# A change to a kernel

A Trainium2 kernel in raw Bass. Each change is traced through the code before it is run; then its result is given, and at the end why.

## The inputs

From the reference program:

~~~python
D_MODEL = 1024
BATCH = 1
SEQ = 512
DEPTH = 2
DEC_BATCH = 8
DEC_SEQ = 4
PAST_LEN = 4096
PAGE_SIZE = 128
N_A_LAYERS = DEPTH // 2
N_B_LAYERS = DEPTH - N_A_LAYERS
CONV_WIDTH = 31
D_FF = 4 * D_MODEL
N_HEADS = 8
QK_NOPE_DIM = 128
QK_ROPE_DIM = 64
V_HEAD_DIM = 128
Q_LORA = 768
KV_LORA = 256
ROPE_BASE = 10000.0
Q_BLOCK = 128
RMS_EPS = 1e-6
LN_EPS = 1e-5
ATTN_SCALE = (QK_NOPE_DIM + QK_ROPE_DIM) ** -0.5
kernel_name = 'yoco_conformer_conv_mla_decoder_step'
_drawn_inputs = setup_inputs
def setup_inputs(seed: int = 0) -> dict:
    key = jax.random.key(seed)
    ks = iter(jax.random.split(key, 40))
    f32 = jnp.float32
    n_pages = PAST_LEN // PAGE_SIZE
    n_used = DEC_BATCH * n_pages
    n_phys = (n_used * 5) // 4
    def nrm(shape, scale):
        return jax.random.normal(next(ks), shape, f32) * scale
    def gain(shape):
        return 1.0 + nrm(shape, 0.05)
    na, nbl = N_A_LAYERS, N_B_LAYERS
    d = D_MODEL
    page_table = jax.random.permutation(next(ks), n_phys)[:n_used].reshape(DEC_BATCH, n_pages).astype(jnp.int32)
    return {
        'x_prompt': nrm((BATCH, SEQ, d), 1.0),
        'x_sample': nrm((DEC_BATCH, DEC_SEQ, d), 1.0),
        'state_conv': nrm((na, DEC_BATCH, CONV_WIDTH - 1, d), 0.5),
        'cache_ckv': nrm((n_phys, PAGE_SIZE, KV_LORA), 1.0),
        'cache_kpe': nrm((n_phys, PAGE_SIZE, QK_ROPE_DIM), 1.0),
        'page_table': page_table,
        'g_mix': gain((DEPTH, d)),
        'g_ffn': gain((DEPTH, d)),
        'w_up': nrm((DEPTH, d, D_FF), d ** -0.5),
        'w_down': nrm((DEPTH, D_FF, d), 0.5 * D_FF ** -0.5),
        'w_pw1': nrm((na, d, 2 * d), d ** -0.5),
        'b_pw1': nrm((na, 2 * d), 0.02),
        'w_dw': nrm((na, CONV_WIDTH, d), CONV_WIDTH ** -0.5),
        'b_dw': nrm((na, d), 0.02),
        'g_cln': gain((na, d)),
        'b_cln': nrm((na, d), 0.02),
        'w_pw2': nrm((na, d, d), d ** -0.5),
        'b_pw2': nrm((na, d), 0.02),
        'g_kv_in': gain((d,)),
        'w_dkv': nrm((d, KV_LORA), d ** -0.5),
        'g_ckv': gain((KV_LORA,)),
        'w_kr': nrm((d, QK_ROPE_DIM), d ** -0.5),
        'w_uk': nrm((KV_LORA, N_HEADS, QK_NOPE_DIM), KV_LORA ** -0.5),
        'w_uv': nrm((KV_LORA, N_HEADS, V_HEAD_DIM), KV_LORA ** -0.5),
        'w_dq': nrm((nbl, d, Q_LORA), d ** -0.5),
        'g_q': gain((nbl, Q_LORA)),
        'w_uq': nrm((nbl, Q_LORA, N_HEADS * QK_NOPE_DIM), Q_LORA ** -0.5),
        'w_qr': nrm((nbl, Q_LORA, N_HEADS * QK_ROPE_DIM), Q_LORA ** -0.5),
        'w_o': nrm((nbl, N_HEADS * V_HEAD_DIM, d), (N_HEADS * V_HEAD_DIM) ** -0.5),
        'g_final': gain((d,)),
    }
def setup_inputs(seed=0):
    import zlib
    import numpy as np
    out = dict(_drawn_inputs(seed))
    spreads = {}
    factors = {'cache_ckv': 2.77,
     'cache_kpe': 5.254,
     'b_pw1': 2.716,
     'b_cln': 4.382,
     'b_pw2': 2.711,
     'g_q': 8.0}
    for name, (base, spread) in spreads.items():
        noise = np.random.default_rng([zlib.crc32(name.encode()), seed]).standard_normal(out[name].shape)
        drawn = base * np.exp(spread * noise) if base else spread * noise
        out[name] = __import__('jax').numpy.asarray(drawn.astype(out[name].dtype))
    for name, factor in factors.items():
        out[name] = (out[name] * factor).astype(out[name].dtype)
    return out
~~~

## The kernel

This version passes the check below. Parts that the changes do not touch are left out, as marked.

~~~python
from contextlib import ExitStack
import concourse.bass as bass
import numpy as np
from concourse import mybir
F32 = mybir.dt.float32
F32R = mybir.dt.float32r
I32 = mybir.dt.int32
ALU = mybir.AluOpType
ACT = mybir.ActivationFunctionType
AX = mybir.AxisListType
P = 128
D = 1024
DC = D // P
NP = 512
NB, NT = 8, 4
NS = NB * NT
T = NP + NS
HALF = T // 2
KH = DC // 2
# ... lines 20 to 22 left out
FB = FF // D
PAIRS = (FB - 1) * DC // 2
TAPS = 31
HIST = TAPS - 1
SB = 32
GROUPS = P // SB
PE_TAPS = 28
# ... lines 30 to 36 stand in the diff
QC, KC = QL // P, KL // P
PAST, PAGE = 4096, 128
PAGES = PAST // PAGE
RPC = 8
CK = P * RPC
CPS = PAST // CK
# ... lines 43 to 45 left out
SETS = 4
SK = CK // 2
NSC = NCH // 2
SPB = CPS // 2
# ... lines 50 to 55 left out
VEC, at = {}, 0
# ... lines 57 to 62 left out
CON, at = {}, 0
# ... lines 64 to 68 left out
    def __init__(self, eng, sem, lag=0, n=0):
        self.eng, self.sem, self.n = eng, sem, n - lag
# ... lines 71 to 78 left out
    units, blocks = [], []
    def block(name, n, k, cols, dmas=1):
# ... lines 81 to 127 left out
        x.after = None if held[x.place] is None else max(held[x.place:x.place + wide])
# ... lines 129 to 140 left out
def decoder_program(nc, xT, hist, vecs, cons, rope_tab, rows0, page_table, cache_ckv, cache_kpe, w_pw1, w_pw2, w_up, w_down,
                    w_dkv, w_kr, w_dq, w_uq, w_qr, w_uk, w_ukT, w_uv, w_o,
                    o_y, o_convp, o_convs, o_ckv, o_kpe):
    units, blocks = plan()
# ... lines 145 to 157 left out
    with ExitStack() as ctx:
        def sb(name, shape, dt=F32, to=ctx):
            return to.enter_context(nc.sbuf_tensor(name, shape, dt))
        def sem(name):
            return ctx.enter_context(nc.semaphore(name))
# ... lines 163 to 165 left out
        wh, wl = sb("wh", [P, 2, D], F32R), sb("wl", [P, 2, D], F32R)
        t0, t1 = sb("t0", [P, T]), sb("t1", [P, T])
        sq = sb("sq", [P, 2, T])
        acc = sb("acc", [P, T])
        rstd = sb("rstd", [P, T])
        vec, con = sb("vec", [P, NVEC]), sb("con", [P, NCON])
        qs = sb("qs", [P, KC + 2, NB, NS])
        eps = sb("eps", [P, 3])
# ... lines 174 to 178 left out
        ps = ctx.enter_context(nc.psum_tensor("ps", [P, 8, 512], F32))
        first_half = ExitStack()
        xh = sb("xh", [P, DC, T], F32R, first_half)
# ... lines 182 to 184 left out
        xl = sb("xl", [P, DC, T], F32R, first_half)
# ... lines 186 to 199 left out
        mean, acc2 = sb("mean", [P, T], F32, conv_mem), sb("acc2", [P, T], F32, conv_mem)
        invd = sb("invd", [P, P], F32, conv_mem)
        sm, var, rs = sb("sm", [P, 5, 2], F32, conv_mem), sb("var", [P, 5], F32, conv_mem), sb("rs", [P, 5], F32, conv_mem)
# ... lines 203 to 245 left out
        yo = sb("yo", [P, DC, T], F32, last_mem)
        last_mem.close()
        s_vec, s_con, s_hist, s_idx, s_att = (sem(n) for n in ("s_vec", "s_con", "s_hist", "s_idx", "s_att"))
        s_x = [sem(f"s_x{i}") for i in range(4)]
        w_in = [sem("w_in0"), sem("w_in1")]
        w_hi, w_lo = sem("w_hi"), sem("w_lo")
        mm, freed = sem("mm"), sem("freed")
        src, hi, lo = sem("src"), sem("hi"), sem("lo")
        t_in, t_sum, t_hi, t_lo = sem("t_in"), sem("t_sum"), sem("t_hi"), sem("t_lo")
        w_sum_dve, w_sum_pool = sem("w_sum_dve"), sem("w_sum_pool")
        u_copy, u_first, u_read = sem("u_copy"), sem("u_first"), sem("u_read")
        sq_src, sq_out, sq_used = sem("sq_src"), sem("sq_out"), sem("sq_used")
        sum_mm, root, recip = sem("sum_mm"), sem("root"), sem("recip")
        setup = sem("setup")
        dve_at, act_at, pool_at = sem("dve_at"), sem("act_at"), sem("pool_at")
        gate_in, gate = sem("gate_in"), sem("gate")
        u_out = sem("u_out")
        diag_out, conv_mm, conv_used = sem("diag_out"), sem("conv_mm"), sem("conv_used")
        part_act, part_dve, fold_mm = sem("part_act"), sem("part_dve"), sem("fold_mm")
        half_sum, half_mm, mean_out = sem("half_sum"), sem("half_mm"), sem("mean_out")
        stat_in, mean_mm, small_mm, var_out, rs_out, rs_mm = (
            sem(n) for n in ("stat_in", "mean_mm", "small_mm", "var_out", "rs_out", "rs_mm"))
        y_in = sem("y_in")
# ... lines 269 to 280 left out
        ko_mm, ko_out = sem("ko_mm"), sem("ko_out")
        n_mm, n_max, n_exp, n_pt, n_out = (sem(n) for n in ("n_mm", "n_max", "n_exp", "n_pt", "n_out"))
        zeros = sem("zeros")
        e_in, e_diff, e_exp, e_wn, e_fold, e_mm, e_out = (
# ... lines 285 to 290 stand in the diff
        ident4 = con[:, CON["ident4"]:CON["ident4"] + SB]
        ident32 = ident4[0:NS, :]
        def V(name, c=0):
            return vec[:, VEC[name] + c:VEC[name] + c + 1]
# ... lines 295 to 298 left out
            return nat[:, m - 2, :] if 2 <= m < CB - 1 else (nat0, nat1, nat6)[min(m, 2)][:, :]
        def rotaries(j):
            m = j % CB
            return kp[:, m - 2, :] if 2 <= m < CB - 1 else (kp0, kp1, kp6)[min(m, 2)][:, :]
# ... lines 303 to 311 stand in the diff
            return ps[:, (near, near + 1, 6, 2 - near, 4, 5, 7)[i], 0:HALF]
        act_of = ((mh, ml), (mh2, ml2))
        wsum = wuv[:, :, :, :].rearrange("p c h m -> p (c h m)").rearrange("p (s k m) -> p s k m", s=4, k=KH)
        S1, S2, S3, S4 = range(4)
        T1, T2, T3, T4N = range(4)
        def f32(ap):
            return ap.bitcast(F32)
        RING = (0, 1, 2, 7)
        SUMS = ps[:, 6:8, 0:HALF]
        def conv_bank(c):
            return 4 if c < DC - 1 else 0
        blocks5 = [slice(j * P, (j + 1) * P) for j in range(4)] + [slice(T - P, T)]
        RSTD = ps[:, 4:6, :].rearrange("p a b -> p (a b)")[:, 0:T]
# ... lines 325 to 328 left out
        TOFF = [0, 4 * P, 7 * P, 9 * P]
        TW = [4 * P, 3 * P, 2 * P, P]
# ... lines 331 to 334 left out
        def weight(w, u):
            un = units[u]
            at = un.place * KH * P
            return w[:, :, :].rearrange("p a b -> p (a b)")[:, at:at + un.nk * un.m].rearrange("p (c m) -> p c m", c=un.nk)
        def weight_raw(u):
            un = units[u]
            if un.kind == "uk":
                return wuk[:, :, un.n, :]
            if un.kind == "uv":
                return wuv[:, :, 2 * un.n:2 * un.n + 2, :].rearrange("p c h m -> p c (h m)")
            if un.kind == "sum":
                return wsum[:, un.c, :, :]
            b = blocks[un.block]
            place = raw[:, un.block % 2, 0:b["k"] * b["cols"]].rearrange("p (c m) -> p c m", c=b["k"])
            return place[:, un.k0:un.k0 + un.nk, un.col:un.col + P]
# ... lines 350 to 353 left out
        NORMS = [DC, DC, DC, DC, KC, QC, DC, DC]
# ... lines 355 to 360 left out
        def _(sp):
# ... lines 362 to 388 left out
            sp.dma_start(vec[:, :], vecs).then_inc(s_vec, 16)
            load(0)
            for i in range(4):
                sp.dma_start(x[:, 2 * i:2 * i + 2, :], xT[:, 2 * i:2 * i + 2, :]).then_inc(s_x[i], 16)
            sp.dma_start(con[:, :], cons).then_inc(s_con, 16)
# ... lines 394 to 396 left out
            sp.dma_start(pt[:, :], page_table).then_inc(s_idx, 16)
            sp.dma_start(r0[:, :], rows0).then_inc(s_idx, 16)
            for n in range(2, MB[0] + FB * DC - 2):
                if n == units[U_PW2].block + 2:
                    sp.wait_ge(state_out, 2)
                    sp.dma_start(o_convp, sc[:, :, :]).then_inc(s_out, 16)
                    sp.dma_start(o_convs, ss_[:, :, :, :]).then_inc(s_out, 16)
                load(n)
            sp.wait_ge(s_out, 32)
            sp.wait_ge(mm, LD[0] - 4)
            sp.dma_start(rope[:, :, :], rope_tab).then_inc(s_att, 16)
            sp.dma_start(wuk[:, :, :, :], w_uk.rearrange("(c p) h d -> p c h d", p=P)).then_inc(s_att, 16)
            load(MB[0] + FB * DC - 2)
            sp.dma_start(wuv[:, :, :, :], w_uv.rearrange("(c p) h v -> p c h v", p=P)).then_inc(s_att, 16)
            sp.dma_start(wukT[:, :, :], w_ukT).then_inc(s_att, 16)
            load(MB[0] + FB * DC - 1)
            for n in range(MB[0] + FB * DC, units[U_WO].block):
                if blocks[n]["name"] == "qr" and blocks[n]["n"] == 0:
                    sp.wait_ge(src, FB * DC + 3)
                    sp.dma_start(o_ckv, kv[:, 0:KC, :]).then_inc(s_out, 16)
                    sp.dma_start(o_kpe, kv[0:ROPE, KC, :]).then_inc(s_out, 16)
                load(n)
            for n in range(units[U_WO].block, len(blocks)):
                load(n)
            for c in range(DC - YP):
                if c < YP:
                    sp.wait_ge(y_out2, c + 1)
                    sp.dma_start(o_y[:, DC - YP + c, :], yo[:, DC - YP + c, :]).then_inc(s_out, 16)
                sp.wait_ge(y_out, c + 1)
                sp.dma_start(o_y[:, c, :], yo[:, c, :]).then_inc(s_out, 16)
            sp.wait_ge(s_out, 64 + 16 * DC)
        @block.gpsimd
        def _(pool):
            pf = nc.gpsimd
            def low(u):
                pool.wait_ge(w_hi, u + 1)
                pf.tensor_tensor(weight(wl, u), weight_raw(u), f32(weight(wh, u)), ALU.subtract).then_inc(w_lo, 1)
            def third_sum(layer, q):
                n = MB[layer] + DC // 2 + 2 * q
                pool.wait_ge(w_in[n % 2], blocks[n]["landed"])
                if q > 0:
                    pool.wait_ge(w_lo, LU[layer] + (q - 1) * PAIR + FACTORS)
                a11, a12, a21, a22 = pair_raw(layer, q)
                pf.tensor_tensor(wsum[:, S3, :, :], a11, a21, ALU.subtract).then_inc(w_sum_pool, 1)
            def fourth_sum(layer, q):
                pool.wait_ge(w_sum_dve, 2 * (layer * PAIRS + q) + 2)
                a11, a12, a21, a22 = pair_raw(layer, q)
                pf.tensor_tensor(wsum[:, S4, :, :], a12, wsum[:, S2, :, :], ALU.subtract).then_inc(w_sum_pool, 1)
            def mlp(layer):
# ... lines 446 to 448 left out
                for q in range(PAIRS):
                    u = LU[layer] + q * PAIR
                    low(u)
                    low(u + 1)
                    fourth_sum(layer, q)
                    for j in range(2, PAIR):
                        low(u + j)
                    if q + 1 < PAIRS:
                        third_sum(layer, q + 1)
                for j in range(DC):
                    low(LD[layer] + j)
            def diagonals(c):
                pool.wait_ge(s_con, 16)
                if c >= 2:
                    pool.wait_ge(conv_mm, c - 1)
                w = vec[:, VEC["w_dw"] + c * TAPS:VEC["w_dw"] + c * TAPS + PE_TAPS]
# ... lines 465 to 471 stand in the diff
            pool.wait_ge(diag_out, 1)
            pool.wait_ge(w_lo, 4)
            pf.memset(qs[64:128, KC, :, :], 0.0).then_inc(zeros, 1)
            pool.wait_ge(zeros, 1)
            pf.memset(qs[0:64, KC + 1, :, :], 0.0).then_inc(zeros, 1)
            pool.wait_ge(zeros, 2)
            pool.wait_ge(s_idx, 32)
            for k in range(CPS):
                pf.tensor_scalar(rows[:, :, k], pt[:, :], float(PAGE // RPC), None, ALU.mult).then_inc(pool_at, 1)
            pool.wait_ge(pool_at, CPS)
            for b in range(NB):
                pf.tensor_tensor(rows[:, b, :], rows[:, b, :], r0[:, :], ALU.add).then_inc(pool_at, 1)
# ... lines 484 to 494 left out
            def gather(j):
                if j >= CB:
                    pool.wait_ge(ko_mm, 1 + (j - CB) // 2 + 1)
                at = rows[:, j // CPS, j % CPS:j % CPS + 1]
# ... lines 499 to 512 left out
            pf.memset(fold_new[:, :, :], 0.0).then_inc(zeros, 1)
            pool.wait_ge(zeros, 3)
            pf.memset(e_g[:, SETS, :, 0], -BIG).then_inc(zeros, 1)
            pool.wait_ge(zeros, 4)
            pf.memset(e_g[:, SETS, :, 1], 0.0).then_inc(zeros, 1)
            pool.wait_ge(zeros, 5)
            low(U_WO)
            low(U_WO + 1)
            pool.wait_ge(pv_mm, NH)
            for j in range(4, NCH):
                gather(j)
            for u in range(U_WO + 2, ML[1]):
# ... lines 525 to 530 stand in the diff
        def _(act):
            af = nc.scalar
            src_, lo_sq, root_in = Seq(act, src), Seq(act, sq_used, 2), Seq(act, sum_mm)
            sq_in, gate_ = Seq(act, sq_src), Seq(act, gate_in)
            own = Seq(act, act_at)
            def load_roots():
                af.activation(eps[:, 2:3], eps[:, 0:1], ACT.Sqrt).then_inc(act_at, 1)
                own()
            def high(u):
                un = units[u]
                if un.kind == "sum":
# ... lines 542 to 551 left out
                af.activation(weight(wh, u), weight_raw(u), ACT.Copy).then_inc(w_hi, 1)
# ... lines 553 to 555 left out
            def split_hi(dst, a, scale=1.0):
                af.activation(dst, a, ACT.Copy, scale=scale).then_inc(hi, 1)
            nsq = [0]
            def square(a):
                lo_sq()
                af.activation(sq[:, nsq[0] % 2, :], a, ACT.Square).then_inc(sq_out, 1)
                nsq[0] += 1
            def root_of(dim, e=0, to=None):
                root_in()
                af.activation(halves(to or rstd[:, :]), SUMS, ACT.Sqrt, bias=eps[:, e:e + 1],
                              scale=1.0 / dim).then_inc(root, 1)
            def rotate(u):
                for k in range(4):
                    to, of = slice(32 * k, 32 * k + 32), slice(32 * (k ^ 1), 32 * (k ^ 1) + 32)
                    a = t0[of, :] if u == U_KR else ps[of, 2 * (u % 2):2 * (u % 2) + 2, 0:HALF]
                    af.activation(t1[to, :] if u == U_KR else halves(t1[to, :]), a, ACT.Copy).then_inc(rot, 1)
            def squares_after(c):
                for k in STAT_AFTER.get(c, ()):
                    sq_in()
                    square(v[:, k, :])
            def partial(c):
                act.wait_ge(conv_mm, c + 1)
                if c > 0:
                    act.wait_ge(fold_mm, c)
                for i in range(2):
                    af.activation(vst[:, i, :], ps[:, conv_bank(c) + i, :], ACT.Copy).then_inc(part_act, 1)
# ... lines 582 to 594 left out
            act.wait_ge(s_con, 16)
            for c in range(DC):
# ... lines 597 to 600 left out
                af.activation(t1[:, :], t1[:, :], ACT.Sigmoid, bias=V("b_pw1", DC + c)).then_inc(gate, 1)
                if c == DC - 1:
                    act.wait_ge(u_out, 2 * DC)
                    af.activation(ss_[:, :, :, :].rearrange("p c b t -> p (c b) t"),
                                  exs[:, :, :, NT:NT + HIST].rearrange("p c b t -> p (c b) t"), ACT.Copy).then_inc(state_out, 1)
                    af.activation(sc[:, :, :], ext[:, :, NP:NP + HIST], ACT.Copy).then_inc(state_out, 1)
                if c > 0:
# ... lines 608 to 615 stand in the diff
            af.activation(rs[:, :], var[:, :], ACT.Sqrt, bias=eps[:, 1:2], scale=1.0).then_inc(root, 1)
            y_ = Seq(act, y_in)
            for c in range(DC):
                y_()
                t = (t0, t1)[c % 2][:, :]
                af.activation(t, t, ACT.Silu, bias=V("b_cln", c), scale=V("g_cln", c)).then_inc(act_at, 1)
                own()
                split_hi(mh[:, c, :], t)
            def new_x(u, dst, g):
                ahead(u)
                c = units[u].n
                act.wait_ge(freed, units[u].done)
# ... lines 628 to 631 left out
            def scaled_x(layer, g, k):
# ... lines 633 to 635 left out
                for e in range(2):
                    c = k + e * KH
                    af.activation(bb[:, k % 2, e, :], x[:, c, :], ACT.Copy, scale=V(g, c)).then_inc(t_in, 1)
            def token_high(layer, k):
                act.wait_ge(t_sum, 4 * (layer * KH + k) + 4)
                af.activation(th[:, k, :, :], tt[:, k % 2, :, :], ACT.Copy).then_inc(t_hi, 1)
            def squared(f, j):
# ... lines 643 to 645 left out
                af.activation(act_of[f % 2][0][:, j, :], t, ACT.Square).then_inc(hi, 1)
# ... lines 647 to 703 left out
            for part in (slice(0, 64), slice(64, P)):
                at = slice(0, 2) if part.start == 0 else slice(2, 4)
# ... lines 706 to 772 left out
            for h in range(NH):
# ... lines 774 to 794 left out
                af.activation(mh[:, h, 0:NP], ps[:, 7, :], ACT.Copy).then_inc(pv_hi, 1)
                if h + 1 < NH and (h + 1) % 2 == 0:
                    rotary_samples((h + 1) // 2)
            def weights_out(b):
                act.wait_ge(e_diff, b + 1)
                af.activation(e_w[:, :, :], e_d[:, :, :], ACT.Exp, scale=SCALE).then_inc(e_exp, 1)
            def folded_out(b):
                act.wait_ge(e_mm, b + 1)
                af.activation(os_[:, :, :, NT * b:NT * b + NT].rearrange("p c h t -> p (c h) t"),
                              FOLDED.rearrange("p (a t) -> p a t", t=NT), ACT.Copy).then_inc(e_out, 1)
            def probs_out(i):
                act.wait_ge(kp_mm, i + 1)
                af.activation(pts[:, :, :].rearrange("p a b -> p (a b)"), ps[:, 5, :], ACT.Copy).then_inc(kp_out, 1)
# ... lines 808 to 813 left out
            af.activation(pn[:, :, :].rearrange("p a b -> p (a b)"), ps[0:NS, 5, 0:2 * P], ACT.Copy).then_inc(n_out, 1)
# ... lines 815 to 827 left out
            af.activation(mh[:, :, NP:T], ps[:, 5, 0:NH * NS].rearrange("p (h s) -> p h s", s=NS), ACT.Copy).then_inc(s_hi, 1)
            for c in range(DC):
                new_x(U_WO + c, xh2, "g_ffn1")
            mlp(1, "g_ffn1")
            for c in range(DC):
                u = LD[1] + c
                ahead(u)
# ... lines 835 to 841 stand in the diff
            hi_, sq_, root_, own = Seq(dve, hi), Seq(dve, sq_out), Seq(dve, root), Seq(dve, dve_at)
            nsq = [0]
            def link(ins):
                ins.then_inc(dve_at, 1)
                own()
            nlo = [0]
            def low(dst, a, high, scale=None):
                nlo[0] += 1
                hi_()
                if scale is None:
                    df.tensor_tensor(dst, a, f32(high), ALU.subtract).then_inc(lo, 1)
                else:
                    df.scalar_tensor_tensor(dst, a, scale, f32(high), ALU.mult, ALU.subtract).then_inc(lo, 1)
            def low_done():
                dve.wait_ge(lo, nlo[0])
            def add_square(begin):
                sq_()
                a = sq[:, nsq[0] % 2, :]
                if begin:
                    df.tensor_copy(acc[:, :], a).then_inc(sq_used, 1)
                else:
                    df.tensor_tensor(acc[:, :], acc[:, :], a, ALU.add).then_inc(sq_used, 1)
                nsq[0] += 1
                dve.wait_ge(sq_used, nsq[0])
            def reciprocal(to=None):
                root_()
                r = to or rstd[:, :]
                link(df.reciprocal(r, r))
            def scaled(u, dst):
                dve.wait_ge(mm, u + 1)
                df.tensor_tensor(halves(dst), acc_of(u), halves(rstd[:, :]), ALU.mult).then_inc(freed, 1)
                dve.wait_ge(freed, units[u].done)
            df.memset(eps[:, 0:1], RMS_EPS).then_inc(setup, 1)
            df.memset(eps[:, 1:2], LN_EPS).then_inc(setup, 1)
            link(df.memset(ext[:, :, 0:HIST], 0.0))
            link(df.memset(invd[:, :], 1.0 / D))
# ... lines 878 to 883 stand in the diff
            dve.wait_ge(s_hist, 16)
            dve.wait_ge(s_con, 16)
            def gates(c):
                dve.wait_ge(mm, 2 * c + 2)
                df.tensor_tensor(halves(t1[:, :]), acc_of(2 * c + 1), halves(rstd[:, :]), ALU.mult).then_inc(gate_in, 1)
                dve.wait_ge(gate_in, c + 1)
                dve.sem_inc(freed, 1)
            def gated(c):
                dve.wait_ge(gate, c + 1)
                df.scalar_tensor_tensor(ext[:, c, HIST:], t0[:, 0:NP], V("b_pw1", c), t1[:, 0:NP], ALU.add, ALU.mult).then_inc(u_out, 1)
                df.scalar_tensor_tensor(exs[:, c, :, HIST:], t0[:, NP:T].rearrange("p (b t) -> p b t", t=NT), V("b_pw1", c),
                                        t1[:, NP:T].rearrange("p (b t) -> p b t", t=NT), ALU.add, ALU.mult).then_inc(u_out, 1)
                dve.wait_ge(u_out, 2 * c + 2)
            def sample_taps(c):
                w = vec[:, VEC["w_dw"] + c * TAPS:VEC["w_dw"] + (c + 1) * TAPS].unsqueeze(1).to_broadcast([P, NB, TAPS])
                for t in range(NT):
                    df.tensor_tensor(tap[:, :, t, :], exs[:, c, :, t:t + TAPS], w, ALU.mult).then_inc(dve_at, 1)
# ... lines 901 to 904 left out
            def dve_taps(c):
                dst = v[:, c, 0:NP]
                for k in range(PE_TAPS, TAPS):
                    w, a = V("w_dw", c * TAPS + k), ext[:, c, k:k + NP]
                    if k == PE_TAPS:
                        link(df.tensor_scalar(dst, a, w, V("b_dw", c), ALU.mult, ALU.add))
                    else:
                        link(df.scalar_tensor_tensor(dst, a, w, dst, ALU.mult, ALU.add))
            def partial(c):
                dve.wait_ge(conv_mm, c + 1)
                if c > 0:
                    dve.wait_ge(fold_mm, c)
                for i in range(2, GROUPS):
                    df.tensor_copy(vst[:, i, :], ps[:, conv_bank(c) + i, :]).then_inc(part_dve, 1)
            def finish(c):
# ... lines 920 to 925 stand in the diff
                else:
                    link(df.tensor_tensor(total, total, a, ALU.add))
            def square_to(total, begin):
                sq_()
                a = sq[:, nsq[0] % 2, :]
                if begin:
                    df.tensor_copy(total, a).then_inc(sq_used, 1)
                else:
                    df.tensor_tensor(total, total, a, ALU.add).then_inc(sq_used, 1)
                nsq[0] += 1
                dve.wait_ge(sq_used, nsq[0])
            def statistics(c):
                if c < EARLY:
                    add_to(acc[:, :], v[:, c, :], c == 0)
                    if c == EARLY - 1:
                        dve.sem_inc(half_sum, 1)
                    return
                for k in STAT_AFTER[c]:
                    df.tensor_tensor(v[:, k, :], v[:, k, :], mean[:, :], ALU.subtract).then_inc(sq_src, 1)
                    nsub[0] += 1
                    dve.wait_ge(sq_src, nsub[0])
                    add_to(acc[:, :], v[:, k, :], k == 0)
                    square_to(acc2[:, :], k == 0)
            nsub = [0]
# ... lines 950 to 953 left out
            for c in range(DC):
                if c + 1 < DC:
                    scaled(2 * c + 2, t0[:, :])
                if c == EARLY + 1:
                    dve.wait_ge(half_mm, 1)
                    df.tensor_scalar(halves(mean[:, :]), SUMS, 1.0 / (EARLY * P), None, ALU.mult).then_inc(mean_out, 1)
                    dve.wait_ge(mean_out, 1)
                if 0 < c < DC - 1:
                    finish(c - 1)
                if c + 1 < DC:
                    gates(c + 1)
# ... lines 965 to 998 stand in the diff
                    normed_v(c + 1)
                low(ml[:, c, :], (t0, t1)[c % 2][:, :], mh[:, c, :])
            def new_x(u, dst, high, g, bias=None):
                c = units[u].n
                dve.wait_ge(mm, u + 1)
                if bias is None:
                    df.tensor_tensor(halves(x[:, c, :]), acc_of(u), halves(x[:, c, :]), ALU.add).then_inc(freed, 1)
                else:
                    df.scalar_tensor_tensor(halves(x[:, c, :]), acc_of(u), V(bias, c), halves(x[:, c, :]), ALU.add, ALU.add).then_inc(freed, 1)
                dve.wait_ge(freed, units[u].done)
                low(dst[:, c, :], x[:, c, :], high[:, c, :], V(g, c))
                add_square(c == 0)
            dve.wait_ge(s_out, 32)
            for c in range(DC):
                new_x(U_PW2 + c, xl, xh, "g_ffn0", "b_pw2")
            def relu(dst, a, scale, sem_=None):
                ins = df.scalar_tensor_tensor(dst, a, 0.0, scale, ALU.max, ALU.mult)
# ... lines 1016 to 1019 left out
            def down(u, c):
                dve.wait_ge(mm, u + 1)
                df.tensor_tensor(halves(x[:, c, :]), acc_of(u), halves(x[:, c, :]), ALU.add).then_inc(freed, 1)
            def token_sums(layer, k):
# ... lines 1024 to 1028 left out
                df.tensor_tensor(tt[:, i, T1, :], near[:, TB], near[:, TA], ALU.subtract).then_inc(t_sum, 1)
                df.tensor_tensor(tt[:, i, T3, :], far[:, TB], near[:, TB], ALU.subtract).then_inc(t_sum, 1)
                dve.wait_ge(t_sum, 4 * n + 1)
                df.tensor_tensor(tt[:, i, T2, :], far[:, TB], tt[:, i, T1, :], ALU.subtract).then_inc(t_sum, 1)
                dve.wait_ge(t_sum, 4 * n + 3)
                df.tensor_tensor(tt[:, i, T4N, :], far[:, TA], tt[:, i, T2, :], ALU.subtract).then_inc(t_sum, 1)
            def token_low(layer, k):
                dve.wait_ge(t_hi, layer * KH + k + 1)
                df.tensor_tensor(tl[:, k, :, :], tt[:, k % 2, :, :], f32(th[:, k, :, :]), ALU.subtract).then_inc(t_lo, 1)
# ... lines 1038 to 1226 left out
            def collect(b):
# ... lines 1228 to 1230 left out
                at, g = SPB * (b % 2), NS * (b % SETS)
# ... lines 1232 to 1243 left out
            def weights(b):
# ... lines 1245 to 1253 left out
                df.tensor_scalar(wn[:, :, :], e_w[:, :, :], e_m[:, 2:3], None, ALU.mult).then_inc(e_wn, 1)
# ... lines 1255 to 1262 left out
            df.tensor_scalar(nmxn[:, :], stn[:, :, 0], -SCALE, None, ALU.mult).then_inc(n_max, 2)
            keys(0, (3, 5, 7, 9))
            for i in range(NSC):
# ... lines 1266 to 1268 left out
                df.tensor_scalar(nmx[:, i % SETS:i % SETS + 1], m, -SCALE, None, ALU.mult).then_inc(ks_max, 1)
# ... lines 1270 to 1283 left out
            df.tensor_tensor(ml[:, :, NP:T], ps[:, 5, 0:NH * NS].rearrange("p (h s) -> p h s", s=NS), f32(mh[:, :, NP:T]), ALU.subtract).then_inc(s_lo, 1)
            for c in range(DC):
                new_x(U_WO + c, xl2, xh2, "g_ffn1")
            mlp(1, FB * DC + 3 + NH // 2)
            for c in range(DC):
# ... lines 1289 to 1300 stand in the diff
            lo_, root_ = Seq(pe, lo), Seq(pe, root, 1)
# ... lines 1302 to 1310 stand in the diff
                cols = cols or [(h, slice(h * HALF, (h + 1) * HALF), HALF) for h in range(2)]
# ... lines 1312 to 1320 stand in the diff
                nsum[0] += 1
                pe.wait_ge(sq_used, sum(NORMS[:nsum[0]]))
                root_()
                for h in range(2):
                    m = tf.matmul(ps[:, 6 + h, 0:HALF], ones, acc[:, h * HALF:(h + 1) * HALF], start=True, stop=True)
                m.then_inc(sum_mm, 1)
            def query_sums():
                nsum[0] += 1
                pe.wait_ge(sq_used, sum(NORMS[:nsum[0]]))
                root_()
                for i in range(4):
                    tf.matmul(ps[:, 6, i:i + 1], acc[:, i * P:(i + 1) * P], ones[:, 0:1], start=True, stop=True)
                tf.matmul(ps[:, 6, 4:4 + NS], ones, acc[:, NP:T], start=True, stop=True).then_inc(sum_mm, 1)
            def run(u0, n, ah, al, fresh=True):
                for j in range(n):
                    product(u0 + j, ah, al, fresh and j == 0)
                    if j == 0:
                        sums()
            def tap_products(c):
                pe.wait_ge(diag_out, c + 1)
                pe.wait_ge(u_out, 2 * (c + 1))
                if 0 < c < DC - 1:
                    pe.wait_ge(conv_used, c)
# ... lines 1344 to 1350 stand in the diff
                            part = slice(SB * i, SB * (i + 1))
                            m = tf.matmul(ps[SB * j:SB * (j + 1), conv_bank(c) + i, :], diag[part, c % 2, s + j, :], ext[part, c, s + j:s + j + NP],
                                          start=(s == 0), stop=(s == PE_TAPS - GROUPS))
                m.then_inc(conv_mm, 1)
            def fold_products(c):
                pe.wait_ge(part_act, 2 * (c + 1))
                pe.wait_ge(part_dve, 2 * (c + 1))
                for i in range(GROUPS):
                    m = tf.matmul(ps[SB * i:SB * (i + 1), conv_bank(c), :], ident4, vst[:, i, :], start=True, stop=True)
                m.then_inc(fold_mm, 1)
            def total(matrix, a):
                for h in range(2):
                    m = tf.matmul(ps[:, 6 + h, 0:HALF], matrix, a[:, h * HALF:(h + 1) * HALF], start=True, stop=True)
                return m
            def product_pair(u, ah, al):
                def chunk(w_, k):
                    for n, (w, a) in enumerate(((wh, ah), (wh, al), (wl, ah))):
                        for h in range(2):
                            m = tf.matmul(ps[:, 2 * (w_ % 2) + h, 0:HALF], weight(w, w_)[:, k, :], a[:, k, h * HALF:(h + 1) * HALF],
                                          start=(k == 0 and n == 0), stop=(k == DC - 1 and n == 2))
                    return m
                begin(u)
                begin(u + 1)
# ... lines 1374 to 1378 left out
                    if k >= LAG:
                        chunk(u + 1, k - LAG)
                for k in range(DC - LAG, DC):
# ... lines 1382 to 1393 stand in the diff
                    total(ones, acc).then_inc(half_mm, 1)
                if 0 < c < DC - 1:
                    fold_products(c - 1)
                if c + 1 < DC:
# ... lines 1398 to 1413 stand in the diff
            for j in range(5):
                at = slice(0, P) if j < 4 else slice(P - NS, P)
                m = tf.matmul(RSTD[:, j * P:j * P + (P if j < 4 else NS)], rs[:, j:j + 1].to_broadcast([P, P]), ident[:, at],
                              start=True, stop=True)
            m.then_inc(rs_mm, 1)
            product_pair(U_PW2, mh, ml)
            for c in range(2, DC):
                product(U_PW2 + c, mh, ml)
            def factor(u, i, ah, al, part):
                pe.wait_ge(w_lo, u + i + 1)
                hw, lw = weight(wh, u + i), weight(wl, u + i)
                for k in range(KH):
                    for n, (w, a) in enumerate(((hw, ah), (hw, al), (lw, ah))):
                        m = tf.matmul(factor_out(u, i), w[:, k, :], part(a, k), start=(k == 0 and n == 0), stop=(k == KH - 1 and n == 2))
                m.then_inc(mm, 1)
            def down_half(u, ah, al):
                k0 = units[u].k0
                pe.wait_ge(w_lo, u + 1)
                if k0 == 0:
                    pe.wait_ge(freed, units[u].out - 1)
# ... lines 1434 to 1513 left out
            def turned(h):
                pe.wait_ge(pr_out, 4 * h + 4)
                for j in range(4):
                    for i in range(j, 4):
                        at = (3 * P if j == 3 else 0) + (i - j) * P
                        at = at - P if j == 3 else at
# ... lines 1520 to 1523 left out
            def outputs(h):
                pe.wait_ge(freed, units[UV[h // 2][1]].done)
                for j in range(4):
                    if j < 3:
                        pe.wait_ge(pt_lo, 3 * h + j + 1)
                    at = slice(TOFF[j], TOFF[j] + TW[j])
# ... lines 1530 to 1612 left out
            def folded(b):
# ... lines 1614 to 1616 left out
                for c in range(KC):
                    cols = slice(c * P, (c + 1) * P)
# ... lines 1619 to 1680 left out
            for h in range(NH):
                for k in range(KC):
                    m = tf.matmul(ps[:, 5, h * NS:(h + 1) * NS], wuv[:, k, h, :], os_[:, k, h, :], start=(k == 0), stop=(k == KC - 1))
            m.then_inc(s_mm, 1)
            out_first(U_WO + 1, range(DC))
            pe.wait_ge(s_lo, 1)
            for c in range(2):
                out_second(U_WO + c)
# ... lines 1689 to 1695 stand in the diff
    import concourse.bacc as bacc
    from concourse.bass_utils import run_bass_kernel_spmd as run_kernel
    n = np.asarray
    features = lambda a: n(a).reshape(-1, P).T
    tokens = np.concatenate([n(x_prompt)[0], n(x_sample).reshape(NS, D)], 0)
# ... lines 1701 to 1738 left out
~~~

## The check

Each version is built for the chip and then run in the instruction-level simulator with its race detector on. The run must end, and the outputs must be finite and agree with the reference within bounds. A version can fail by a data race, a semaphore race, a deadlock, NaN or inf, wrong values, a read of memory that it has not written, or a refusal by the build. The simulator fills memory that was never written with NaN and refuses most reads of bytes that still belong to an earlier tile. The race detector takes semaphore waits and drains, with what follows from them, as order. Queue order serves between TensorE's matmuls and transposes, except in the row-tile case below; on another engine it does not order a compute instruction's write after an earlier compute instruction's read, whatever the distance. It also counts as data races, when nothing orders them, two engines on one PSUM bank and 32-partition quadrant, reads included; two matmuls from different row tiles of one tiling mode into one bank and quadrant; and two Pool instructions in which different Q7 cores both read or both write the same 16 partitions, the cores being counted from each operand's start partition. A wait on an engine's compute instruction covers its earlier compute instructions. Most reads of SBUF or PSUM bytes last written under another tensor's name are refused, padding included.

## Change 1, to the kernel above

~~~diff
--- before.py
+++ after.py
@@ -30,7 +30,7 @@
 EARLY = 2
 STAT_AFTER = {2: (0, 2), 3: (1, 3), 4: (4,), 5: (5,), 6: (6,), 7: (7,)}
 LAG = 3
-YP = 3
+YP = 2
 NH = 8
 ROPE = 64
 QL, KL = 768, 256
@@ -285,6 +285,7 @@
             sem(n) for n in ("e_in", "e_diff", "e_exp", "e_wn", "e_fold", "e_mm", "e_out"))
         s_mm, s_hi, s_lo = sem("s_mm"), sem("s_hi"), sem("s_lo")
         y_out, y_out2, s_out = sem("y_out"), sem("y_out2"), sem("s_out")
+        f_mm, f_sum, f_root, f_recip = (sem(n) for n in ("f_mm", "f_sum", "f_root", "f_recip"))
         ident = con[:, CON["ident"]:CON["ident"] + P]
         ones = con[:, CON["ones"]:CON["ones"] + P]
         cos, sin = rope[:, 0, :], rope[:, 1, :]
@@ -303,9 +304,10 @@
         mask_new = con[:, CON["maskn"]:CON["maskn"] + 2 * NS].rearrange("p (a b) -> p a b", a=2)
         def halves(ap):
             return ap.rearrange("p (a b) -> p a b", a=2)
+        def bank_of(u):
+            return 4 if u == 2 else 2 * (units[u].out % 2)
         def acc_of(u):
-            b = 2 * (units[u].out % 2)
-            return ps[:, b:b + 2, 0:HALF]
+            return ps[:, bank_of(u):bank_of(u) + 2, 0:HALF]
         TA, TB = slice(0, HALF), slice(HALF, T)
         def factor_out(u, i):
             near = 2 * (units[u].out % 2)
@@ -465,7 +467,7 @@
                 pf.tensor_tensor(diag[:, c % 2, :, :], ident4.unsqueeze(1).to_broadcast([P, PE_TAPS, SB]),
                                  w.unsqueeze(2).to_broadcast([P, PE_TAPS, SB]), ALU.mult).then_inc(diag_out, 1)
             low(0)
-            low(1)
+            pool.wait_ge(w_lo, 2)
             low(2)
             low(3)
             diagonals(0)
@@ -525,6 +527,7 @@
                 low(u)
             mlp(1)
             pool.wait_ge(recip, 1)
+            pool.wait_ge(y_in, 2 * DC)
             for c in range(DC - YP, DC):
                 pf.tensor_tensor(yo[:, c, :], yo[:, c, :], rstd[:, :], ALU.mult).then_inc(y_out2, 1)
         @block.scalar
@@ -608,8 +611,8 @@
                     partial(c - 1)
                 squares_after(c - 2)
             load_roots()
+            squares_after(DC - 2)
             partial(DC - 1)
-            squares_after(DC - 2)
             squares_after(DC - 1)
             root_in()
             act.wait_ge(var_out, 1)
@@ -835,7 +838,10 @@
                 act.wait_ge(freed, units[u].done)
                 square(x[:, c, :])
                 af.activation(yo[:, c, :], x[:, c, :], ACT.Copy, scale=V("g_final", c)).then_inc(y_in, 1)
-            root_of(D)
+            act.wait_ge(f_sum, 1)
+            af.activation(t0[:, 16:21], t0[:, 0:5], ACT.Sqrt, bias=eps[:, 0:1], scale=1.0 / D).then_inc(f_root, 1)
+            act.wait_ge(f_mm, 3)
+            af.activation(rstd[:, :], RSTD, ACT.Copy).then_inc(recip, 1)
         @block.vector
         def _(dve):
             df = nc.vector
@@ -878,6 +884,9 @@
             dve.wait_ge(s_vec, 16)
             for c in range(DC):
                 low(xl[:, c, :], x[:, c, :], xh[:, c, :], V("g_mix0", c))
+            dve.wait_ge(w_lo, 1)
+            dve.wait_ge(w_hi, 2)
+            df.tensor_tensor(weight(wl, 1), weight_raw(1), f32(weight(wh, 1)), ALU.subtract).then_inc(w_lo, 1)
             for c in range(DC):
                 add_square(c == 0)
             reciprocal()
@@ -920,6 +929,8 @@
                 dve.wait_ge(fold_mm, c + 1)
                 df.tensor_tensor(v[:, c, 0:NP], v[:, c, 0:NP], ps[:, conv_bank(c), :], ALU.add).then_inc(conv_used, 1)
                 dve.wait_ge(conv_used, c + 1)
+            def shifted(c):
+                link(df.tensor_tensor(v[:, c, :], v[:, c, :], mean[:, :], ALU.subtract))
             def add_to(total, a, begin):
                 if begin:
                     link(df.tensor_copy(total, a))
@@ -965,34 +976,48 @@
                     gated(c + 1)
                     sample_taps(c + 1)
                 dve_taps(c)
-                partial(c)
-                if c == DC - 1:
-                    finish(c - 1)
-                if c > 0:
-                    statistics(c - 1)
-            finish(DC - 1)
-            statistics(DC - 1)
+                if c < DC - 1:
+                    partial(c)
+                    if c > 0:
+                        statistics(c - 1)
+            k = DC - 2
+            finish(k)
+            df.tensor_tensor(v[:, k, :], v[:, k, :], mean[:, :], ALU.subtract).then_inc(sq_src, 1)
+            nsub[0] += 1
+            dve.wait_ge(sq_src, nsub[0])
+            shifted(DC - 1)
+            add_to(acc[:, :], v[:, k, :], False)
+            partial(DC - 1)
+            square_to(acc2[:, :], False)
             dve.sem_inc(stat_in, 1)
+            dve.wait_ge(fold_mm, DC)
+            df.tensor_tensor(v[:, DC - 1, 0:NP], v[:, DC - 1, 0:NP], ps[:, conv_bank(DC - 1), :], ALU.add).then_inc(sq_src, 1)
+            dve.wait_ge(small_mm, 1)
+            link(df.tensor_copy(sm[:, :, :], ps[:, 5, 0:10].rearrange("p (a b) -> p a b", b=2)))
             def centred(c):
                 df.tensor_tensor(halves(v[:, c, :]), halves(v[:, c, :]), SUMS, ALU.subtract).then_inc(sq_src, 1)
             dve.wait_ge(mean_mm, 1)
-            for c in range(3):
+            for c in range(2):
                 centred(c)
-            dve.wait_ge(small_mm, 1)
-            link(df.tensor_scalar(sm[:, :, :], ps[:, 4, 0:10].rearrange("p (a b) -> p a b", b=2), 1.0 / D, None, ALU.mult))
+            dve.wait_ge(small_mm, 2)
+            sq_()
+            dve.sem_inc(sq_used, 1)
+            nsq[0] += 1
+            link(df.tensor_tensor(sm[:, :, :], ps[:, 4, 0:10].rearrange("p (a b) -> p a b", b=2), sm[:, :, :], ALU.add))
             link(df.tensor_tensor(var[:, :], sm[:, :, 0], sm[:, :, 0], ALU.mult))
             df.tensor_tensor(var[:, :], sm[:, :, 1], var[:, :], ALU.subtract).then_inc(var_out, 1)
-            for c in range(3, 5):
-                centred(c)
+            centred(2)
             root_()
             df.reciprocal(rs[:, :], rs[:, :]).then_inc(rs_out, 1)
-            for c in range(5, DC):
+            for c in range(3, DC - 1):
                 centred(c)
-            dve.wait_ge(rs_mm, 1)
-            dve.wait_ge(sq_src, 2 * DC)
             def normed_v(c):
                 df.tensor_tensor((t0, t1)[c % 2][:, :], v[:, c, :], RSTD, ALU.mult).then_inc(y_in, 1)
+            dve.wait_ge(rs_mm, 1)
+            dve.wait_ge(sq_src, 2 * DC - 1)
             normed_v(0)
+            centred(DC - 1)
+            dve.wait_ge(sq_src, 2 * DC)
             for c in range(DC):
                 if c + 1 < DC:
                     low_done()
@@ -1289,12 +1314,18 @@
                 u = LD[1] + c
                 dve.wait_ge(mm, u + 1)
                 df.tensor_tensor(halves(x[:, c, :]), acc_of(u), halves(x[:, c, :]), ALU.add).then_inc(freed, 1)
-                add_square(c == 0)
+                if c < DC - 1:
+                    add_square(c == 0)
+            dve.wait_ge(f_mm, 1)
+            link(df.tensor_copy(t0[:, 0:5], ps[:, 7, 0:5]))
+            dve.wait_ge(f_mm, 2)
+            df.tensor_tensor(t0[:, 0:5], ps[:, 6, 0:5], t0[:, 0:5], ALU.add).then_inc(f_sum, 1)
+            dve.wait_ge(f_root, 1)
+            df.reciprocal(t0[:, 16:21], t0[:, 16:21]).then_inc(f_recip, 1)
             dve.wait_ge(y_in, 2 * DC)
-            reciprocal()
-            dve.sem_inc(recip, 1)
+            dve.wait_ge(f_mm, 3)
             for c in range(DC - YP):
-                df.tensor_tensor(yo[:, c, :], yo[:, c, :], rstd[:, :], ALU.mult).then_inc(y_out, 1)
+                df.tensor_tensor(yo[:, c, :], yo[:, c, :], RSTD, ALU.mult).then_inc(y_out, 1)
         @block.tensor
         def _(pe):
             tf = nc.tensor
@@ -1302,9 +1333,9 @@
             nsum = [0]
             def begin(u):
                 pe.wait_ge(w_lo, u + 1)
-                if units[u].out >= 2:
+                if units[u].out > 2:
                     pe.wait_ge(freed, units[u].out - 1)
-            def product(u, ah, al, fresh=False, cols=None):
+            def product(u, ah, al, fresh=False, cols=None, norm_at=None):
                 begin(u)
                 hw, lw = weight(wh, u), weight(wl, u)
                 nk = units[u].nk
@@ -1312,9 +1343,12 @@
                 for k in range(nk):
                     if fresh:
                         lo_()
+                    if k == norm_at:
+                        pe.wait_ge(s_con, 16)
+                        sums()
                     for n, (w, a) in enumerate(((hw, ah), (hw, al), (lw, ah))):
                         for bank, part, width in cols:
-                            m = tf.matmul(ps[:, 2 * (u % 2) + bank, 0:width], w[:, k, :], a[:, k, part],
+                            m = tf.matmul(ps[:, bank_of(u) + bank, 0:width], w[:, k, :], a[:, k, part],
                                           start=(k == 0 and n == 0), stop=(k == nk - 1 and n == 2))
                 m.then_inc(mm, 1)
             def sums():
@@ -1344,7 +1378,7 @@
                 if c == DC - 1:
                     pe.wait_ge(freed, 2 * DC)
                 for s in range(0, PE_TAPS, GROUPS):
-                    if c == DC - 1 and s == 2 * GROUPS:
+                    if c == DC - 1 and s == 4 * GROUPS:
                         fold_products(c - 1)
                     for i in range(GROUPS):
                         for j in range(GROUPS):
@@ -1382,12 +1416,10 @@
                     m = chunk(u + 1, k)
                 m.then_inc(mm, 1)
             product(0, xh, xl, True)
-            pe.wait_ge(s_con, 16)
-            sums()
             product(1, xh, xl)
             for c in range(DC):
                 if c + 1 < DC:
-                    product(2 * c + 2, xh, xl)
+                    product(2 * c + 2, xh, xl, norm_at=2 if c == 0 else None)
                 if c == EARLY + 1:
                     pe.wait_ge(half_sum, 1)
                     pe.wait_ge(part_dve, 2 * c)
@@ -1398,16 +1430,28 @@
                     product(2 * c + 3, xh, xl)
                 if c == 0:
                     root_()
+                    pe.wait_ge(freed, 3)
                 if c == EARLY + 1:
                     pe.wait_ge(mean_out, 1)
                 tap_products(c)
             fold_products(DC - 1)
+            def mean_part(a, begin, end):
+                for h in range(2):
+                    m = tf.matmul(ps[:, 6 + h, 0:HALF], invd[:, :], a[:, h * HALF:(h + 1) * HALF], start=begin, stop=end)
+                return m
+            def small_part(bank, at, a):
+                for j, b in enumerate(blocks5):
+                    m = tf.matmul(ps[:, bank, at + 2 * j:at + 2 * j + 1], a[:, b], invd[:, 0:1], start=True, stop=True)
+                return m
             pe.wait_ge(stat_in, 1)
-            total(invd[:, :], acc).then_inc(mean_mm, 1)
-            for j, b in enumerate(blocks5):
-                for e, a in enumerate((acc, acc2)):
-                    m = tf.matmul(ps[:, 4, 2 * j + e:2 * j + e + 1], a[:, b], ones[:, 0:1], start=True, stop=True)
-            m.then_inc(small_mm, 1)
+            mean_part(acc, True, False)
+            small_part(5, 0, acc)
+            small_part(5, 1, acc2).then_inc(small_mm, 1)
+            pe.wait_ge(sq_src, DC)
+            mean_part(v[:, DC - 1, :], False, True).then_inc(mean_mm, 1)
+            small_part(4, 0, v[:, DC - 1, :])
+            pe.wait_ge(sq_out, 2 * DC)
+            small_part(4, 1, sq[:, (2 * DC - 1) % 2, :]).then_inc(small_mm, 1)
             nsum[0] += 1
             pe.sem_inc(sum_mm, 1)
             pe.wait_ge(rs_out, 1)
@@ -1689,7 +1733,20 @@
             for c in range(2, DC):
                 product(U_WO + c, mh, ml)
             mlp(1, xh2, xl2)
-            sums()
+            def last_sums(bank, a):
+                for j, b in enumerate(blocks5):
+                    m = tf.matmul(ps[:, bank, j:j + 1], a[:, b], ones[:, 0:1], start=True, stop=True)
+                m.then_inc(f_mm, 1)
+            pe.wait_ge(sq_used, sum(NORMS) - 1)
+            last_sums(7, acc)
+            pe.wait_ge(sq_out, sum(NORMS))
+            last_sums(6, sq[:, (sum(NORMS) - 1) % 2, :])
+            pe.wait_ge(f_recip, 1)
+            for j in range(5):
+                at = slice(0, P) if j < 4 else slice(P - NS, P)
+                m = tf.matmul(RSTD[:, j * P:j * P + (P if j < 4 else NS)], t0[:, 16 + j:17 + j].to_broadcast([P, P]), ident[:, at],
+                              start=True, stop=True)
+            m.then_inc(f_mm, 1)
 def kernel(x_prompt, x_sample, state_conv, cache_ckv, cache_kpe, page_table, g_mix, g_ffn, w_up, w_down,
            w_pw1, b_pw1, w_dw, b_dw, g_cln, b_cln, w_pw2, b_pw2, g_kv_in, w_dkv, g_ckv, w_kr, w_uk, w_uv,
            w_dq, g_q, w_uq, w_qr, w_o, g_final):
~~~

### Trace

1. The hunks in diff order.
- `YP` goes from 3 to 2: the Pool/DVE split of the final multiply over `yo`.
- New semaphores `f_mm, f_sum, f_root, f_recip`.
- `bank_of(u)`: unit 2 goes to banks 4,5, others to `2 * (out % 2)`.
- Pool: `low(1)` becomes `pool.wait_ge(w_lo, 2)`.
- Pool tail: added wait `y_in >= 2 * DC`.
- ACT: `squares_after(DC - 2)` precedes `partial(DC - 1)`.
- ACT tail: the root works on `t0[:, 16:21]`, then copies `RSTD` to `rstd`.
- DVE: the low part of weight 1; `shifted`; statistics of chunks 6 and 7; `sm` in two parts through banks 5 and 4; a new order of `centred`.
- DVE tail: seven `add_square`, small sums, reciprocal, multiply by `RSTD`.
- PE: `begin` waits only from `out > 2`; `norm_at`; the fold of chunk 6 at s == 16; `wait_ge(freed, 3)`; split mean and small sums; `last_sums` and a broadcast into `RSTD`.

2. Weight 1. Can `w_lo` be met by the wrong increment? Pool increments to 1 in `low(0)`. DVE waits for `w_lo` 1 and `w_hi` 2, subtracts and makes it 2. Pool waits for 2 before `low(2)`. The increments are chained, so PE's `begin(1)` at 2 has one meaning. ACT's startup order is left out, so whether `high(1)` precedes its third square cannot be read.

3. Unit 2. `product(2)` writes banks 4,5; at k == 2, `sums()` writes banks 6,7 with `start=True`. A start clears only its own bank, so the open groups in 4,5 keep their bits. Unit 3 (out 3) waits for `freed` 2, which covers unit 1 in banks 2,3. Unit 4 waits for 3 and uses banks 0,1. `tap_products(0)` writes banks 4 to 7: `freed` 3 covers DVE's `scaled(2)` reading 4,5, and `root_()` (second call, value 1) covers ACT's read of 6,7. If ACT took its root before `high(2)`, a cycle would arise, since `sum_mm` now comes inside unit 2; those ACT lines are left out and prove nothing.

4. Product banks changed from `u % 2` to `out % 2`. DVE already reads `acc_of`, which uses `out`. The PW2, WO and first-layer readers all go through it, while `rotate` uses `u % 2` on `ps`. The plan lines are left out, so the parity agreement cannot be fully shown; the old code required it for every unit that `product` writes and that is read through `acc_of`.

5. Chunks 6 and 7. At c = 6 DVE does `partial(6)` and `statistics(5)`, leaving `sq_src` at 6. At c = 7 it does only `dve_taps(7)`. PE folds chunk 6 at s = 16 into bank 4 while the taps fill banks 0..3; `part_act` and `part_dve` are both 14 by then. `finish(6)` follows, then the subtraction makes `sq_src` 7, which ACT awaits before the square. No loop appears: ACT's `partial(7)` waits for `conv_mm` 8 and `fold_mm` 7, neither of which needs ACT after the square. The `vst` overwrite is closed by `fold_mm` 7.

6. Is chunk 7 counted once? `shifted(7)` subtracts `mean` over all T columns, and after `fold_mm` 8 bank 0 is added to the first NP columns, making `sq_src` 8. PE adds v[7] to the open groups in 6,7 with `start=False`; bank 5 and bank 4 starts do not clear those. Banks 5 and 4 give sums of chunks 0..6 and 7 with `invd` = 1/D, so `sm` needs no further scale. Squares: index 15 sits in `sq[:, 1]`, and PE waits for `sq_out` 16. DVE raises `sq_used` to 16 only after `small_mm` 2, so ACT cannot overwrite it early.

7. Centring. `sq_src` goes 9, 10 for chunks 0,1, then 11, then 15 after chunk 6, which is `2 * DC - 1`. Chunk 7 makes 16. Its overwrite follows PE's reads (`small_mm` 2) and ACT's square (`sq_()`). `RSTD` in 4,5 is written after `rs_out`, itself after DVE's reads of both banks. Only DVE reads it there.

8. Final sums. NORMS total 8+8+8+8+2+6+8+8 = 56. DVE skips one square, so `sq_used` ends at 55, PE's wait. The last square is index 55, slot 1, and PE waits for `sq_out` 56. `last_sums(7, acc)` and `last_sums(6, ...)` each raise `f_mm` by one. DVE reads bank 7 while PE fills bank 6, which are distinct banks. The `t0` chain runs `f_sum`, `f_root`, `f_recip`, each waited for by the next engine.

9. Final broadcast. For j = 0..3 each matmul writes 128 columns of bank 4; j = 4 writes 32 columns of bank 5 from `ident[:, 96:128]`, matching `blocks5[4]`, whose last 32 tokens are the samples. The third `f_mm` follows. Values look right.

10. Who reads banks 4,5 after that? ACT: `act.wait_ge(f_mm, 3)` then `af.activation(rstd[:, :], RSTD, ACT.Copy).then_inc(recip, 1)`. DVE: `dve.wait_ge(y_in, 2 * DC)`, `dve.wait_ge(f_mm, 3)`, then six multiplies with `RSTD` as an input. Could `y_in` order them? It reaches 16 at ACT's last `yo` copy, before the `RSTD` copy. Could `recip`? Only Pool waits for it; the old `reciprocal()` in this place is gone, and ACT waits on nothing from the multiplies (`y_out` goes to SP). Both engines thus start on the same event and read all 128 partitions of banks 4 and 5. The Trainium skill's PSUM page says ScalarE and VectorE reads of one bank and quadrant collide, reads against reads included, and the check counts this as a data race. Nothing closes it.

11. Pool's part: it multiplies chunks 6,7 by `rstd` in SBUF after `recip` 1 and `y_in` 16; DVE handles 0..5. The slices are disjoint, and SP's loop over six chunks with `c < YP` stores 6 and 7 too. No further fault.

12. Weighing: the unordered ACT and DVE reads of `RSTD` are certain from printed lines on every schedule. The left-out ACT startup order leaves a small chance of an earlier deadlock. The forecast is a data race by PSUM bank conflict at the kernel's tail.

Verdict before the run: it fails with a data race (chance of passing: 5 in 100).

### Result

The version failed with a data race.

~~~text
PsumBankConflict: PSUM bank conflict (core 0): Activation READ(ps) and the earlier DVE READ(ps) both use PSUM bank 4, partitions 0-31, and nothing orders them: the earlier instruction is DVE instruction #1233 and engine Activation is only synchronized with DVE instructions through #1227.
Prior Instruction I-6263 : DVE TensorTensor out=[dt.float32@yo_set+2720:[[4352, 128], [1, 544]]] in=[dt.float32@yo_set+2720:[[4352, 128], [1, 544]], dt.float32@ps_set+2048:[[4096, 128], [1, 544]]] op=AluOpType.mult  update:S[y_out]++1
Current Instruction I-3681 : ACT Activation wait:S[f_mm]>=3 out=[dt.float32@rstd_set:[[544, 128], [1, 544]]] in=[dt.float32@ps_set+2048:[[4096, 128], [1, 544]], 0, 1, 0] func=ActivationFunctionType.Copy  update:S[recip]++1
~~~

## Trying a fix

Step 10 found this: Activation I-3681 is the `RSTD` copy released by `f_mm` 3, DVE #1233 (I-6263) the first multiply raising `y_out`, and both read bank 4. Activation's knowledge ends at DVE #1227. The multiplies need a wait on `recip` 1, the copy's own increment.

~~~diff
--- before.py
+++ after.py
@@ -1325,4 +1325,5 @@
             dve.wait_ge(y_in, 2 * DC)
             dve.wait_ge(f_mm, 3)
+            dve.wait_ge(recip, 1)
             for c in range(DC - YP):
                 df.tensor_tensor(yo[:, c, :], yo[:, c, :], RSTD, ALU.mult).then_inc(y_out, 1)
~~~

All six multiplies now follow the completed copy, so banks 4 and 5 have one reader at a time. No cycle arises: the copy needs `f_mm` 3, which needs `f_recip`, raised earlier on DVE. The old Pool wait for `recip` 1 shows that nothing raised it sooner. `YP`, the small sums and the direct use of `RSTD` stay. The remaining risk is wrong values in the rewritten statistics, which the race could have hidden. Chance of passing: 92 in 100.

The patched version passed the check.

DVE #1233 is not the first multiply, as the try has it, but the sixth: it writes at offset 2720, which is 5 * 544, so chunk 5. Activation's knowledge ends at #1227, so none of the six, #1228 to #1233, was ordered against the copy. The run confirms that the added wait on `recip` 1 is enough in the simulator; it was not run on a chip. It cures the fault: ACT's copy completes before DVE's first multiply. What is given up is DVE multiplying during that copy, an overlap the banks did not allow. ACT could instead wait for `y_out` 6 before the copy, holding Pool back. The old Pool wait does not by itself show that nothing raises `recip` sooner, and some lines are left out; the race detector's silence in the patched run bears it out.

## Why change 1 failed

The deciding rule, from the message and the Trainium skill's PSUM page: two engines on one bank and quadrant at once collide, reads included. Before the change, the multiplies read `rstd` in SBUF, after DVE's own `reciprocal()`. That page measured ScalarE and VectorE reads together raising `PSUM_COLLISION`, with wrong data. A chip would meet the collision when the two reads overlap, which the common wait makes likely; not run here.

The trace in hindsight. Step 10 decided it, and it holds. Rechecked: `sq_src` 6, 7, 8, then 9 to 16; NORMS total 56, with `sq_used` at 55; six DVE multiplies, two on Pool. Step 2's startup order and step 3's possible cycle rested on left-out ACT lines, and step 4's bank parity on left-out plan lines. The failing run reached the tail's ACT copy, so that cycle did not occur. The patched version leaves all three places as they were and passes, which speaks for them, though no run tested any of them alone.

To carry over. When a change makes a result be read straight from PSUM by one engine while another copies the same banks out, look for a wait between the two readers; a common wait on the producing matmul orders neither against the other.
